# A change to a kernel

A Trainium2 kernel in raw Bass. Each change is traced through the code before it is run; then its result is given, and at the end why.

## The inputs

From the reference program:

~~~python
D_MODEL = 1024
BATCH = 1
SEQ = 512
DEPTH = 2
CHUNK = 64
N_A_LAYERS = DEPTH // 2
N_B_LAYERS = DEPTH - N_A_LAYERS
A_HEADS = 8
A_KEY_DIM = 128
A_VAL_DIM = D_MODEL // A_HEADS
A_FORGET_DIM = A_HEADS * A_KEY_DIM
A_IN_DIM = 2 * A_FORGET_DIM + 2 * D_MODEL
B_HEADS = 16
B_HEAD_DIM = D_MODEL // B_HEADS
B_DIM = B_HEADS * B_HEAD_DIM
B_PAST_CHUNKS = 8
B_BAND = (B_PAST_CHUNKS + 1) * CHUNK
REL_CLIP = 256
N_REL = REL_CLIP + CHUNK
FFN_DIM = -(-8 * D_MODEL // (3 * 256)) * 256
NORM_EPS = 1e-6
N_MOD = 6
MASK_VALUE = -1e30
MIN_FORGET = 1e-30
DEPTH_2 = 1
D_INNER = D_MODEL
M_WIDTH = D_INNER // 2
M_HEADS = 4
M_HEAD_DIM = M_WIDTH // M_HEADS
H_WIDTH = D_INNER - M_WIDTH
H_GROUPS = 8
HYENA_ORDER = 2
N_DIR = 2
CHUNK_2 = 128
FILTER_EMB = 33
FILTER_HIDDEN = 64
N_SIN = 3
DECAY_TARGET = 1e-2
FAST_DECAY_PCT = 0.3
SLOW_DECAY_PCT = 1.5
D_FF = 4 * D_MODEL
N_GATE = 2 * N_DIR * M_HEADS
EPS = 1e-6
OFF_MQ = 0
OFF_MK = OFF_MQ + M_WIDTH
OFF_HV = OFF_MK + M_WIDTH
def setup_inputs(seed=0):
    out = dict(first_inputs(seed))
    for name, value in second_inputs(seed + 1).items():
        if name != "x":
            out[name + "_2"] = value
    return out
def setup_inputs(seed=0):
    import zlib
    import numpy as np
    out = dict(_drawn_inputs(seed))
    spreads = {}
    factors = {'norm_mix': 6.774,
     'norm_ffn': 4.657,
     'a_out_norm': 7.838,
     'kv_norm': 8.0,
     'b_rel_bias': 2.927}
    for name, (base, spread) in spreads.items():
        noise = np.random.default_rng([zlib.crc32(name.encode()), seed]).standard_normal(out[name].shape)
        drawn = base * np.exp(spread * noise) if base else spread * noise
        out[name] = __import__('jax').numpy.asarray(drawn.astype(out[name].dtype))
    for name, factor in factors.items():
        out[name] = (out[name] * factor).astype(out[name].dtype)
    return out
~~~

## The kernel

This version passes the check below. Parts that the changes do not touch are left out, as marked.

~~~python
import math
from contextlib import ExitStack
import concourse.bass as bass
from concourse import mybir
F32 = mybir.dt.float32
F32R = mybir.dt.float32r
I8 = mybir.dt.int8
ALU = mybir.AluOpType
ACT = mybir.ActivationFunctionType
AX = mybir.AxisListType
P = 128
SEQ = 512
D = 1024
KC = D // P
TB = SEQ // P
SLOT = 2048
A_HEADS = 8
B_HEADS = 16
HD = D // B_HEADS
REL_CLIP = 256
CHUNK = 64
FFN = 2816
M_HEADS = 4
# ... lines 24 to 30 left out
MASK_VALUE = -1e30
# ... lines 32 to 44 left out
FFN_CH = FFN // P
MLP_CH = D_FF // P
FFN_G = FFN_CH // 2
# ... lines 48 to 53 left out
    def w(label, n, mods=0):
# ... lines 55 to 57 left out
    def one(label, i, mods=0):
# ... lines 59 to 63 left out
    for idx, (label, i) in enumerate(A_SLOTS):
# ... lines 65 to 99 left out
PAIR_STEPS = 10
HEAD_START = [16, 35, 46, 58, 70, 90, 101, 114, 125]
def plan_heads():
    at = {}
    for h in range(A_HEADS):
        first, gap = HEAD_START[h], HEAD_START[h + 1] - HEAD_START[h]
# ... lines 106 to 130 left out
SCALES = {SC1_0: (0, "norm_mix0"), SC2_0: (1, "norm_ffn0"), KSC: (2, "kv_norm"), SC1_1: (3, "norm_mix1"), SC2_1: (4, "norm_ffn1")}
MODS_MIX0, MODS_FFN0, MODS_OUT0, MODS_KV, MODS_ALL = range(5)
MOD_POINTS = [(M_DIRECT, 2), (M_POOLED, 5), (24, 6), (52, 13), (NM, NVMOD)]
assert sum(b <= W_AT[("fo0", 0)] - 1 for b in M_BEFORE) == 24
# ... lines 135 to 148 stand in the diff
                used[W_AT[slots[(i + 1) // (n // len(slots)) - 1]]] = events[0]
    def part(slot):
        events[0] += 1
        used[W_AT[slot]] = events[0]
    out("filt", 3, "dve")
    for o in (0, 1):
        out(f"taps{o}", 2 * TB, "dve")
        out(f"spec{o}", 4, "act", slots=[("spec", 2 * o)])
        out(f"spec{o}", 5, "act", slots=[("spec", 2 * o + 1)])
    for label, i in A_SLOTS:
# ... lines 159 to 173 left out
            if g:
                out(f"fo{layer}_{g - 1}", 8, "dve", 1, [(f"fo{layer}", g - 1)])
    ffn("0")
    out("kk", 8, "act", slots=[("kk", i) for i in range(4)])
# ... lines 178 to 185 stand in the diff
    part(("mv", 0))
    out("mv", 4, "act", slots=[("mv", 1)])
    out("mo", 4, "act", slots=[("mo", 0), ("mo", 1)])
    out("h2", 12, "dve", slots=[("h2", i) for i in range(6)])
    for o in (0, 1):
        for f in range(4):
            out(f"fa{o}_{f}", 1, "act", slots=[("dft", 4 * o)] if f == 3 else ())
            out(f"fb{o}_{f}", 1, "dve", slots=[("dft", 4 * o + 1)] if f == 3 else ())
        part(("dft", 4 * o + 2))
        out(f"iy{o}", 4, "dve", slots=[("dft", 4 * o + 3)])
    out("wo2", 8, "dve", slots=[("wo2", i) for i in range(4)])
    for g in range(MLP_G + 1):
        if g < MLP_G:
# ... lines 199 to 218 stand in the diff
def build(nc, A, stop=None):
    hi_ring, raw_ring = 2, 3
    ctx = ExitStack()
    with ctx:
# ... lines 223 to 226 left out
        bank = [ctx.enter_context(nc.psum_tensor(f"bank{i}", [P, SEQ], F32)) for i in range(8)]
# ... lines 228 to 230 left out
        u_hi = sb("u_hi", [P, KC, SEQ], F32R)
        u_lo = sb("u_lo", [P, KC, SEQ], F32R)
        g_hi = sb("g_hi", [P, NG, SEQ], F32R)
        g_lo = sb("g_lo", [P, NG, SEQ], F32R)
# ... lines 235 to 237 left out
        macc = sb("macc", [P, MRING, 256])
# ... lines 239 to 242 left out
        ident = sb("ident", [P, P])
# ... lines 244 to 247 left out
        scr = sb("scr", [P, 8, SEQ])
# ... lines 249 to 263 left out
        def view(ap, *dims):
            letters = "abcd"[:len(dims)]
            return ap.rearrange(f"p ({' '.join(letters)}) -> p {' '.join(letters)}", **dict(zip(letters, dims)))
        ar = Arena()
# ... lines 268 to 280 left out
        ar = Arena()
# ... lines 282 to 290 left out
        zf = scr[:, 2, :]
        ar = Arena()
        ff_s = view(ar(2 * SEQ), 2, SEQ)
        ff_h = view(ar(2 * SEQ), 2, SEQ)
        Facc = view(ar(KC * SEQ), KC, SEQ)
        ar = Arena()
        b_k = view(ar(KC * SEQ), KC, SEQ)
        b_q = view(ar(KC * SEQ), KC, SEQ)
# ... lines 299 to 310 stand in the diff
        m_v = view(ar(TB * HW), TB, HW)
        m_og = view(ar(M_HEADS * SEQ), M_HEADS, SEQ)
        m_w = view(ar(4 * 1280), 4, 1280)
        m_tri = view(ar(2 * P), 2, P)
        m_sel = view(ar(M_HEADS * P), M_HEADS, P)
        cv = view(ar(2 * SEQ), 2, SEQ)
# ... lines 317 to 328 left out
        ar = Arena(M_HEADS * SEQ)
# ... lines 330 to 342 left out
        product = sem("product")
        free = {"act": sem("out_free_act"), "dve": sem("out_free_dve")}
# ... lines 345 to 348 left out
        rel_in = [rel_in0, rel_in1]
        rel_ready, mask_ready, taps_in = sem("rel_ready"), sem("mask_ready"), sem("taps_in")
# ... lines 351 to 354 left out
        u_t, u_h, u_l = sem("u_t"), sem("u_h"), sem("u_l")
        g_h, g_l = sem("g_h"), sem("g_l")
# ... lines 357 to 362 left out
        at_s, at_sc, at_mx, at_e, at_p, at_tr, at_pt, at_o = (
            sem(x) for x in ("at_s", "at_sc", "at_mx", "at_e", "at_p", "at_tr", "at_pt", "at_o"))
# ... lines 365 to 385 left out
        def free_of(n):
            who, value = FREES[n]
            return free[who], value
        def used(label, i):
            return USED[W_AT[(label, i)]]
# ... lines 391 to 398 left out
        def finished(name, c):
            first = {"ffn0": "wo0", "kv": f"fo0_{FFN_G - 1}", "ffn1": "wo1", "final": f"fo1_{FFN_G - 1}", "post2": "wo2",
                     "mlp_post2": f"mout{MLP_G - 1}"}
            if name == "mix0":
                return x_in, 16
# ... lines 404 to 409 stand in the diff
            return ap.rearrange("p (n two m) -> p n two m", two=2, m=m)[:, :, 1, :]
        @block.sync
        def _(sp):
            sp.dma_start(vec[:, :], A["vec"]).then_inc(vec_in, 16)
            sp.dma_start(f_w1[0:FE, :], A["filt_w1"]).then_inc(filt_in, 16)
            sp.dma_start(f_z[0:FE, :], A["filt_z"]).then_inc(filt_in, 16)
            sp.dma_start(f_w2[0:FH, :, :], A["filt_w23"]).then_inc(filt_in, 16)
            where = []
            w = m = 0
            for s, item in enumerate(STREAM):
# ... lines 420 to 427 left out
                if item[0] == "W":
                    src = A["wts"][W_SOURCE[w]]
                    where.append(("W", w))
                    w += 1
                else:
                    src = A["wts"][M_SOURCE + m]
                    where.append(("M", m))
                    m += 1
                sp.dma_start(raw[s % raw_ring][:, :], src).then_inc(raw_in[s % raw_ring], 16)
            sp.wait_ge(h_upd, 24)
            sp.dma_start(A["out"].rearrange("(c p) t -> p c t", p=P), H[:, :, :]).then_inc(out_done, 16)
            sp.wait_ge(out_done, 16)
        @block.gpsimd
        def _(pl):
# ... lines 442 to 446 left out
            def sum_mods():
                pl.wait_ge(u_l, U_FFN0 + KC)
                for m in range(M_POOLED, NM):
                    s = M_STREAM[m]
                    src = raw[s % raw_ring]
# ... lines 452 to 458 left out
                    pl.tensor_tensor(macc[:, m % MRING, :], src[:, 0:256], src[:, 256:512], ALU.add).then_inc(m_pooled, 1)
# ... lines 460 to 463 left out
            pl.dma_start(f_w4[0:FH, :], A["filt_w4"]).then_inc(taps_in, 16)
            pl.dma_start(win, A["window"]).then_inc(taps_in, 16)
            pl.dma_start(f_bias[0:1, :], A["filt_bias"]).then_inc(taps_in, 16)
            pl.dma_start(ident[:, :], A["ident"]).then_inc(taps_in, 16)
            pl.dma_start(masks, A["masks"]).then_inc(mask_in, 16)
            pl.wait_ge(mask_in, 16)
# ... lines 470 to 484 stand in the diff
            pl.wait_ge(m_in, 32)
            def mask_of(h):
                for d in range(2):
                    pl.wait_ge(ml_w, 2 * h + d + 1)
                    for i in range(TB):
                        c = m_off[d][i] + (0 if d == 0 else i * P)
                        w = m_w[:, 2 * (h % 2) + d, c:c + P]
                        last = pl.tensor_tensor(w, w, m_tri[:, d, :], ALU.mult)
                    last.then_inc(ml_m, 1)
# ... lines 494 to 522 left out
        def _(pe):
            events = [0]
            def three(out, lh, ll, rh, rl, start, stop):
                pe.matmul(out, lh, rh, start=start, stop=False, skip_group_check=True)
                pe.matmul(out, lh, rl, start=False, stop=False, skip_group_check=True)
                return pe.matmul(out, ll, rh, start=False, stop=stop, skip_group_check=True)
            def complete(mm, n=None, slot=None):
                mm.then_inc(product, 1)
                events[0] += 1
# ... lines 532 to 540 stand in the diff
                return w, w_hi[w % hi_ring], w_lo[w % hi_ring]
            def mods(w):
                for m in range(M_DIRECT, NM):
                    if M_BEFORE[m] == w:
                        pe.wait_ge(*summed(m))
# ... lines 546 to 552 left out
            def direct_mod(m):
                s = M_STREAM[m]
                src = raw[s % raw_ring]
# ... lines 556 to 563 left out
            def wait_u(count):
                pe.wait_ge(u_l, count)
            def slot_std(label, i, first, count, nout=2, hook=None):
                w, hi, lo = weights(label, i)
                banks = [claim(first + j) for j in range(nout)]
                for k in range(KC):
                    wait_u(count + k + 1)
                    for j in range(nout):
                        c = k * 256 + j * P
                        mm = three(banks[j][:, :], hi[:, c:c + P], lo[:, c:c + P], u_hi[:, k, :], u_lo[:, k, :],
                                   k == 0, k == KC - 1)
                        if k == KC - 1:
                            complete(mm, first + j, w if j == nout - 1 else None)
                    if hook:
                        hook(k)
                mods(w)
            def slot_tok(label, i, first, count, hook=None):
                w, hi, lo = weights(label, i)
                for kk in range(4):
                    k = 4 * (i % 2) + kk
                    wait_u(count + k + 1)
# ... lines 585 to 591 stand in the diff
                        elif kk == 3 and j == 3:
                            complete(mm, slot=w)
                        if hook and j % 2:
                            hook(2 * kk + j // 2)
                mods(w)
            def slot_four(label, i, first, hi_src, lo_src, ready, start=True, stop=True):
                w, hi, lo = weights(label, i)
                if start:
                    for j in range(4):
                        claim(first + j)
                for k in range(4):
# ... lines 603 to 609 stand in the diff
                        elif k == 3 and j == 3:
                            complete(mm, slot=w)
                mods(w)
            def slot_out(label, g, first, gcount):
                w, hi, lo = weights(label, g)
                for j in range(8):
                    b = claim(first + j)
                    for k in range(2):
                        pe.wait_ge(g_l, gcount + 2 * g + k + 1)
# ... lines 619 to 650 left out
            for o in (0, 1):
# ... lines 652 to 661 left out
                first = FIRST[f"spec{o}"]
# ... lines 663 to 669 left out
                w, hi, lo = weights("spec", 2 * o + 1)
# ... lines 671 to 681 left out
            def gram_bank(j):
                if j >= 2:
                    who, value = gram_free(j - 2)
# ... lines 685 to 710 left out
            def head_out(h):
# ... lines 712 to 719 left out
                for t in range(TB):
                    pe.matmul(b[:, t * P:(t + 1) * P], v[:, t, :], a_p[:, h % 2, t, :], start=(t == 0), stop=False,
                              skip_group_check=True)
# ... lines 723 to 725 left out
                for t in (0, 1):
                    mm = pe.matmul(b[:, 256:512], v[:, t, :], a_off[:, 256 + t * 256:512 + t * 256], start=False, stop=(t == 1),
                                   skip_group_check=True)
# ... lines 729 to 755 left out
            def ffn(layer, ucount, gcount):
                for g in range(FFN_G + 1):
                    if g < FFN_G:
                        for i in (2 * g, 2 * g + 1):
                            slot_std(f"fi{layer}", i, FIRST[f"fi{layer}_{i}"], ucount)
                    if g:
                        slot_out(f"fo{layer}", g - 1, FIRST[f"fo{layer}_{g - 1}"], gcount)
            norm("ffn0")
            ffn("0", U_FFN0, G_FFN0)
            norm("kv")
            for i in range(4):
# ... lines 767 to 814 stand in the diff
            norm("pre2")
            slot_std("mgate", 0, FIRST["mgate"], U_PRE2, nout=1)
            for i in range(4):
                slot_std("mqk", i, FIRST["mqk"] + 2 * i, U_PRE2)
                if i == 1:
                    pe.wait_ge(mg_rows, 1)
                    for what in range(2):
                        for d in range(2):
                            for j in range(TB):
                                c = (what * 8 + d * TB + j) * M_HEADS
                                rows = (gs if what == 0 else gt)[0:M_HEADS, d, j * P:(j + 1) * P]
# ... lines 826 to 833 left out
            pe.wait_ge(free["act"], FREES[FIRST["mv"] + 3][1])
            pe.wait_ge(cv_q, 8)
            pe.wait_ge(free["act"], FREES[FIRST["mo"] + 3][1])
# ... lines 837 to 897 left out
            for c in (10, 11):
                pe.wait_ge(*free_of(FIRST["h2"] + c))
# ... lines 900 to 903 left out
            for o in (0, 1):
                (wa, hi_a, lo_a), (wb, hi_b, lo_b) = weights("dft", 4 * o), weights("dft", 4 * o + 1)
                for f in range(4):
                    for name, w, hi, lo in (("fa", wa, hi_a, lo_a), ("fb", wb, hi_b, lo_b)):
                        n = FIRST[f"{name}{o}_{f}"]
                        b = claim(n)
                        for k in range(4):
                            pe.wait_ge(g_l, G_Z[o] + k + 1)
# ... lines 912 to 936 left out
        def _(act):
            fed = [0]
            def feed(upto):
                while fed[0] <= min(upto, NW - 1):
# ... lines 941 to 943 left out
                    if w >= hi_ring:
                        act.wait_ge(product, USED[w - hi_ring])
                    act.activation(w_hi[w % hi_ring][:, :], raw[s % raw_ring][:, :], ACT.Copy).then_inc(hi_done, 1)
                    fed[0] += 1
            def ahead(label, i):
# ... lines 949 to 955 stand in the diff
                for c in chunks:
                    act.wait_ge(*finished(name, c))
                    if 8 * MAIN[name] + c >= 2:
                        act.wait_ge(sq_add, 8 * MAIN[name] + c - 1)
                    act.activation(sq[c % 2], src[:, c, :], ACT.Square).then_inc(sq_done, 1)
            def root(n):
                act.wait_ge(n_col, n + 1)
                scale = 1.0 / P if 1 <= n <= A_HEADS else 1.0 / D
                act.activation(rt[:, 0:TB], bank[6][:, 0:TB], ACT.Sqrt, bias=zcol[:, 1:2], scale=scale).then_inc(n_root, 1)
            def upper_u(name, count, shift, reuse, between=None):
                fp = FROM_NORM[name]
                for c in range(KC):
                    act.wait_ge(u_t, fp + c + 1)
                    act.wait_ge(product, reuse(c))
                    act.activation(u_hi[:, c, :], tn[c % 4], ACT.Identity, bias=shift(c)).then_inc(u_h, 1)
# ... lines 971 to 981 left out
            act.activation(lbt[:, 1, :], lbt[:, 0, :], ACT.Exp).then_inc(lb_e, 1)
            act.dma_start(H[:, :, :], A["x"].rearrange("(c p) t -> p c t", p=P)).then_inc(x_in, 16)
# ... lines 984 to 987 left out
            for o in (0, 1):
                for t in range(TB):
                    for x in (0, 1):
                        act.wait_ge(tap_done, 8 * o + 2 * t + x + 1)
                        src = tap[:, 2 * x + t % 2, :]
                        if o:
                            act.wait_ge(product, used("spec", 1))
                        if o == x:
                            act.activation(g_hi[:, t, :], src, ACT.Copy).then_inc(g_h, 1)
                        else:
                            act.activation(u_hi[:, t + 4 * o, :], src, ACT.Copy).then_inc(u_h, 1)
# ... lines 999 to 1003 left out
                first = FIRST[f"spec{o}"]
                def spectrum(f):
# ... lines 1006 to 1014 left out
                    else:
# ... lines 1016 to 1018 left out
                        src, scale = (b[0:1, :], 1.0 / (2 * SEQ)) if f == 0 else (spec_ny[0:1, :], 1.0)
# ... lines 1020 to 1038 left out
            def do(events):
                for kind, h, step in events:
                    if kind == "columns":
                        root(1 + h)
                    if kind == "out":
                        step = PAIR_STEPS
# ... lines 1045 to 1085 left out
            def split_y(heads):
                for h in heads:
                    act.wait_ge(a_gated, h + 1)
                    act.wait_ge(product, used("g0", 3))
                    act.activation(u_hi[:, h, :], a_y[:, h, :], ACT.Copy).then_inc(u_h, 1)
# ... lines 1091 to 1094 left out
            def ffn(layer, ucount, gcount, sg):
                ahead_done = 0
                for g in range(FFN_G + 1):
                    if g < FFN_G:
                        for i in (2 * g, 2 * g + 1):
                            n = FIRST[f"fi{layer}_{i}"]
                            ahead(f"fi{layer}", i)
                            if i >= 2:
                                act.wait_ge(*free_of(FIRST[f"fi{layer}_{i - 2}"] + 1))
                            act.activation(ff_s[:, i % 2, :], read(n)[:, :], ACT.Silu).then_inc(sg_done, 1)
                            act.wait_ge(*free_of(n + 1))
                            if g >= 2:
                                act.wait_ge(product, used(f"fo{layer}", g - 2))
                            act.activation(g_hi[:, (gcount + i) % NG, :], ff_h[:, i % 2, :], ACT.Copy).then_inc(g_h, 1)
# ... lines 1109 to 1115 left out
            modulated("kv", U_KV, KSC, KSH, lambda c: used("fi0", FFN_CH - 1))
            for i in range(4):
                ahead("kk", i)
                for j in (0, 1):
                    evacuate(FIRST["kk"] + 2 * i + j, b_k[:, 2 * i + j, :])
            for i in range(4):
                ahead("vv", i)
                if i % 2:
# ... lines 1124 to 1155 stand in the diff
            root(NORM["ffn1"])
            modulated("ffn1", U_FFN1, SC2_1, SH2_1, lambda c: used("wo1", 3))
            ffn("1", U_FFN1, G_FFN1, FFN_CH)
            squares("final", H)
            root(NORM["final"])
            squares("pre2", H)
            root(NORM["pre2"])
            plain("pre2", U_PRE2, "pre2", lambda c: used("fi1", FFN_CH - 1))
# ... lines 1164 to 1166 left out
            def query_key(c):
                act.wait_ge(*free_of(FIRST["mqk"] + c))
# ... lines 1169 to 1172 left out
            act.activation(gt[0:M_HEADS], gt[0:M_HEADS], ACT.Exp, scale=-1.0).then_inc(mg_e, 1)
            act.wait_ge(mg_e, 1)
            act.activation(gt[0:M_HEADS], gt[0:M_HEADS], ACT.Ln, bias=onec[0:M_HEADS, 0:1]).then_inc(mg_l, 1)
            for i in range(4):
# ... lines 1177 to 1183 left out
                if i == 2:
                    act.wait_ge(mg_tr, 1)
                    act.wait_ge(mg_cc, 1)
                    act.activation(m_em, bank[7][:, 32:64], ACT.Exp, scale=-1.0).then_inc(mg_cc, 1)
# ... lines 1188 to 1195 left out
            def weights_of(h):
                for d in range(2):
                    act.wait_ge(ml_a, 2 * h + d + 1)
                    w = m_w[:, 2 * (h % 2) + d, :]
                    act.activation(w, w, ACT.Exp, scale=-1.0).then_inc(ml_w, 1)
# ... lines 1201 to 1281 left out
            for g in range(MLP_G + 1):
                if g < MLP_G:
                    ahead("mi", g)
                    for i in (2 * g, 2 * g + 1):
                        n = FIRST[f"mi{g}"] + i % 2
                        if i >= 2:
                            act.wait_ge(*free_of(FIRST[f"mi{g - 1}"] + i % 2))
# ... lines 1289 to 1291 left out
                if g < MLP_G:
                    for i in (2 * g, 2 * g + 1):
                        n = FIRST[f"mi{g}"] + i % 2
                        act.wait_ge(*free_of(n))
                        if g >= 2:
                            act.wait_ge(product, used("mout", g - 2))
                        act.activation(g_hi[:, (G_MLP + i) % NG, :], ff_h[:, i % 2, :], ACT.Copy).then_inc(g_h, 1)
# ... lines 1299 to 1301 left out
        def _(dve):
# ... lines 1303 to 1308 left out
            def take_mods(point):
                sums, vectors = MOD_POINTS[point]
                dve.wait_ge(mod_sum, sums)
                for e in range(MOD_POINTS[point - 1][1] if point else 0, vectors):
                    b0 = VEC["mod_b0"][0] + e * KC
                    dve.tensor_tensor(modc[:, e * KC:(e + 1) * KC], bank[7][:, e * KC:(e + 1) * KC], vec[:, b0:b0 + KC],
                                      ALU.add).then_inc(mod_col, 1)
                    if e in SCALES:
                        idx, gain = SCALES[e]
                        dve.wait_ge(mod_col, e + 1)
                        dve.scalar_tensor_tensor(acol[:, idx * KC:(idx + 1) * KC], modc[:, e * KC:(e + 1) * KC], 1.0, vcols(gain),
                                                 ALU.add, ALU.mult).then_inc(acol_done, 1)
# ... lines 1321 to 1325 left out
                    dve.tensor_tensor(w_lo[w % hi_ring][:, :], raw[W_STREAM[w] % raw_ring][:, :], w_hi[w % hi_ring][:, :].bitcast(F32),
                                      ALU.subtract).then_inc(lo_done, 1)
                    fed[0] += 1
            def ahead(label, i):
# ... lines 1330 to 1336 stand in the diff
            def lower_g(n, src):
                dve.wait_ge(g_h, n + 1)
                dve.tensor_tensor(g_lo[:, n % NG, :], src, g_hi[:, n % NG, :].bitcast(F32), ALU.subtract).then_inc(g_l, 1)
            def add_square(name, c):
# ... lines 1341 to 1346 left out
                else:
                    dve.wait_ge(sq_add, 8 * k + c)
                    dve.tensor_tensor(ssum, ssum, sq[c % 2], ALU.add).then_inc(sq_add, 1)
# ... lines 1350 to 1352 left out
            def on_diagonal(dst, col):
                return dve.tensor_tensor(dst, ident[:, :].unsqueeze(1).broadcast_to((P, TB, P)),
                                         col.unsqueeze(2).broadcast_to((P, TB, P)), ALU.mult)
            def factors(n):
# ... lines 1357 to 1360 left out
                on_diagonal(diag, rc[:, 0:TB]).then_inc(n_diag, 1)
            def normalised(name, n, count, gain, shift=None):
# ... lines 1363 to 1365 left out
                def lower(c):
                    dve.wait_ge(u_h, count + c + 1)
                    hi = u_hi[:, c, :].bitcast(F32)
# ... lines 1369 to 1372 left out
                    ins.then_inc(u_l, 1)
                for c in range(KC):
                    if c >= 4:
                        dve.wait_ge(u_l, count + c - 3)
# ... lines 1377 to 1390 left out
            def sum_mod(m, k):
                s = M_STREAM[m]
                src, acc = raw[s % raw_ring], macc[:, m % MRING, :]
# ... lines 1394 to 1423 left out
            def lower_taps(o, t):
                for x in (0, 1):
                    src = tap[:, 2 * x + t % 2, :]
# ... lines 1427 to 1430 left out
            for o in (0, 1):
                for t in range(TB):
                    first = FIRST[f"taps{o}"] + 2 * t
# ... lines 1434 to 1537 left out
            def ffn(layer, gcount, sg, gate, mixer, after):
# ... lines 1539 to 1541 left out
                for g in range(FFN_G + 1):
                    if g < FFN_G:
                        for i in (2 * g, 2 * g + 1):
# ... lines 1545 to 1548 left out
                            dve.tensor_tensor(ff_h[:, i % 2, :], ff_s[:, i % 2, :], read(n + 1)[:, :], ALU.mult).then_inc(free["dve"], 1)
                    else:
                        lag(FFN_CH - 1)
                    if g:
                        if g == 1 and layer == "0":
                            take_mods(MODS_OUT0)
                        for c in range(KC):
                            before = FIRST[mixer] if g == 1 else FIRST[f"fo{layer}_{g - 2}"]
# ... lines 1557 to 1563 left out
            modulated("ffn0", NORM["ffn0"], U_FFN0, SC2_0, SH2_0)
            ffn("0", G_FFN0, 0, G2_0, "wo0", "kv")
            add_square("kv", KC - 1)
            factors(NORM["kv"])
            take_mods(MODS_KV)
            modulated("kv", NORM["kv"], U_KV, KSC, KSH)
            for label in ("kk", "vv"):
                for i in range(4):
# ... lines 1572 to 1613 stand in the diff
                    residual("wo1", c, G1_1, free_of(FIRST[f"fo0_{FFN_G - 1}"] + c))
                    if c:
                        add_square("ffn1", c - 1)
            add_square("ffn1", KC - 1)
            factors(NORM["ffn1"])
            modulated("ffn1", NORM["ffn1"], U_FFN1, SC2_1, SH2_1)
            ffn("1", G_FFN1, FFN_CH, G2_1, "wo1", "final")
# ... lines 1621 to 1631 left out
            def outer_taps(n, c, count):
# ... lines 1633 to 1636 left out
                dve.scalar_tensor_tensor(y[:, 0:SEQ - 1], b[:, 1:SEQ], vec[:, w + 40 + c:w + 40 + c + 1], y[:, 0:SEQ - 1],
                                         ALU.mult, ALU.add).then_inc(free["dve"], 1)
            ahead("mgate", 0)
            dve.wait_ge(*free_of(FIRST["mgate"]))
# ... lines 1641 to 1643 left out
            rows = [x[0:M_HEADS] for x in (gi, gf, gt, gs)]
# ... lines 1645 to 1648 left out
            for i in range(4):
# ... lines 1650 to 1652 left out
                if i == 0:
# ... lines 1654 to 1662 left out
                    dve.tensor_tensor(r_t, r_t, r_i, ALU.add).then_inc(mg_rows, 1)
# ... lines 1664 to 1832 left out
W_SOURCE, PACKED = [], []
# ... lines 1834 to 1838 left out
M_SOURCE = len(PACKED)
def pack(inputs):
# ... lines 1841 to 1889 left out
    def rows(w, g):
        return by_rows(w[256 * g:256 * (g + 1)], 2)
    def slot(label, i):
# ... lines 1893 to 1911 left out
        src = {"wo0": f["a_w_out"][0], "kk": kv[:, :D], "qq": f["b_w_q"][0], "wo1": f["b_w_o"][0], "mqk": w2, "mo": w2[:, 3072:],
# ... lines 1913 to 1949 left out
def kernel(**inputs):
# ... lines 1951 to 1954 left out
    arrays, A = {}, {}
    for name, a in pack(inputs).items():
        a = np.ascontiguousarray(a)
        arrays[f"in_{name}"] = a
        A[name] = nc.dram_tensor(f"in_{name}", a.shape, mybir.dt.from_np(a.dtype), kind="ExternalInput").ap()
    A["out"] = nc.dram_tensor("out", (D, SEQ), F32, kind="ExternalOutput").ap()
# ... lines 1961 to 1963 left out
~~~

## The check

Each version is built for the chip and then run in the instruction-level simulator with its race detector on. The run must end, and the outputs must be finite and agree with the reference within bounds. A version can fail by a data race, a semaphore race, a deadlock, NaN or inf, wrong values, a read of memory that it has not written, or a refusal by the build. The simulator fills memory that was never written with NaN and refuses most reads of bytes that still belong to an earlier tile.

## Change 1, to the kernel above

~~~diff
--- before.py
+++ after.py
@@ -135,14 +135,18 @@
 assert sum(b <= W_AT[("kk", 0)] for b in M_BEFORE) == 52
 def plan_outputs():
     first, ready, frees, used = {}, [], [], {}
+    places, before, last = [], [], {}
     count = {"act": 0, "dve": 0}
     events = [0]
-    def out(label, n, who, share=1, slots=()):
+    def out(label, n, who, share=1, slots=(), banks=None):
         first.setdefault(label, len(ready))
         for i in range(n):
             if i % share == 0:
                 count[who] += 1
             frees.append((who, count[who]))
+            places.append(banks[i % len(banks)] if banks else len(places) % 4)
+            before.append(last.get(places[-1]))
+            last[places[-1]] = len(places) - 1
             events[0] += 1
             ready.append(events[0])
             if slots and (i + 1) % (n // len(slots)) == 0:
@@ -178,8 +182,8 @@
     for i in (0, 1):
         part(("vv", 2 * i))
         out(f"vv{i}", 4, "act", slots=[("vv", 2 * i + 1)])
-    out("qq", 8, "act", slots=[("qq", i) for i in range(4)])
-    out("wo1", 8, "dve", slots=[("wo1", i) for i in range(4)])
+    out("qq", 8, "act", slots=[("qq", i) for i in range(4)], banks=(0, 1))
+    out("wo1", 8, "dve", slots=[("wo1", i) for i in range(4)], banks=(0, 1, 2, 3))
     ffn("1")
     out("mgate", 1, "act", slots=[("mgate", 0)])
     out("mqk", 8, "dve", slots=[("mqk", i) for i in range(4)])
@@ -199,20 +203,21 @@
             out(f"mi{g}", 2, "dve", 1, [("mi", g)])
         if g:
             out(f"mout{g - 1}", 8, "dve", 1, [("mout", g - 1)])
-    return first, ready, frees, used
-FIRST, READY, FREES, USED = plan_outputs()
+    return first, ready, frees, used, places, before
+FIRST, READY, FREES, USED, PLACE, BEFORE = plan_outputs()
 GRAM_PER_HEAD = 11
 def gram_free(j):
     h, i = divmod(j, GRAM_PER_HEAD)
     return ("dve", NLEV * h + i + 1) if i < NLEV else ("act", (GRAM_PER_HEAD - NLEV) * h + i - NLEV + 1)
+PAIRS = B_HEADS // 2
 NORM = {"mix0": 0, "ffn0": 9, "kv": 10, "ffn1": 11, "final": 12, "pre2": 13, "post2": 14, "mlp_pre2": 15, "mlp_post2": 16}
 MAIN = {"mix0": 0, "ffn0": 1, "kv": 2, "ffn1": 3, "final": 4, "pre2": 5, "post2": 6, "mlp_pre2": 7, "mlp_post2": 8}
-U_SPEC, U_MIX0, U_YA, U_FFN0, U_KV, U_MIX1, U_O, U_FFN1, U_PRE2 = 0, 8, 16, 24, 32, 40, 48, 56, 64
-U_Y = [72, 80]
-U_MIX2, U_MLP = 88, 96
-G_SPEC, G_FFN0, G_FFN1 = 0, 8, 8 + FFN_CH
-G_Z = [8 + 2 * FFN_CH, 12 + 2 * FFN_CH]
-G_MLP = 16 + 2 * FFN_CH
+U_SPEC, U_MIX0, U_YA, U_FFN0, U_KV, U_MIX1, U_O, U_FFN1, U_PRE2 = 0, 8, 16, 24, 32, 40, 48, 52, 60
+U_Y = [68, 76]
+U_MIX2, U_MLP = 84, 92
+G_SPEC, G_FFN0, G_O, G_FFN1 = 0, 8, 8 + FFN_CH, 12 + FFN_CH
+G_Z = [12 + 2 * FFN_CH, 16 + 2 * FFN_CH]
+G_MLP = 20 + 2 * FFN_CH
 NG = 4
 MRING = 6
 FROM_NORM = {"mix0": 0, "ffn0": 8, "kv": 16, "mix1": 24, "ffn1": 32, "pre2": 40, "mlp_pre2": 48}
@@ -299,12 +304,12 @@
         b_v = view(ar(TB * D), TB, D)
         b_T = view(ar(2 * SEQ), 2, SEQ)
         b_off = [0, 128, 384, 768]
-        b_s = [ar(1280), scr[:, 4:7, :].rearrange("p a b -> p (a b)")[:, 0:1280]]
-        b_pt = scr[:, 0:4, :]
-        b_mx = ar(8)
-        b_sm = ar(8)
-        b_rc = ar(8)
-        b_dg = view(ar(2 * TB * P), 2, TB, P)
+        b_s = [ar(1280), ar(1280), macc[:, :, :].rearrange("p a b -> p (a b)")[:, 0:1280]]
+        pt_row, pt_words = 384, 3 * 384 + SEQ
+        b_pt = [scr[:, :, :].rearrange("p a b -> p (a b)")[:, x * pt_words:(x + 1) * pt_words] for x in (0, 1)]
+        b_mx = ar(16)
+        b_sm = ar(16)
+        b_rc = ar(16)
         ar = Arena()
         m_qk = view(ar(8 * SEQ), 8, SEQ)
         m_h = m_qk[:, 0:M_HEADS, :]
@@ -404,6 +409,10 @@
             if name in ("pre2", "mlp_pre2"):
                 return h_upd, (0 if name == "pre2" else 8) + c + 1
             return free_of(FIRST[first[name]] + c)
+        def pair_event(h, j):
+            return 8 * (h // 2) + 2 * j + h % 2
+        def o_ready(pc):
+            return (g_l, G_O + pc + 1) if pc < 4 else (u_l, U_O + pc - 3)
         def left_half(ap, m):
             return ap.rearrange("p (n two m) -> p n two m", two=2, m=m)[:, :, 0, :]
         def right_half(ap, m):
@@ -470,15 +479,14 @@
             pl.tensor_copy(a_mask, masks.rearrange("p (l t) -> p l t", l=NLEV)).then_inc(mask_ready, 1)
             sum_mods()
             pl.wait_ge(*finished("kv", KC - 1))
-            for h in range(B_HEADS + 1):
-                if h < B_HEADS:
-                    if h >= 2:
-                        pl.wait_ge(at_sc, 4 * (h - 1))
-                    pl.dma_start(b_T[:, h % 2, :], A["rel"][h]).then_inc(rel_in[h % 2], 16)
-                if h:
-                    g = h - 1
-                    pl.wait_ge(rel_in[g % 2], 16 * (g // 2 + 1))
-                    pl.memset(b_T[0:CHUNK, g % 2, SEQ - CHUNK:SEQ], MASK_VALUE).then_inc(rel_ready, 1)
+            for h in range(B_HEADS):
+                if h >= 2:
+                    pl.wait_ge(at_sc, pair_event(h - 2, TB - 1) + 1)
+                pl.dma_start(b_T[:, h % 2, :], A["rel"][h]).then_inc(rel_in[h % 2], 16)
+                if h % 2:
+                    for g in (h - 1, h):
+                        pl.wait_ge(rel_in[g % 2], 16 * (g // 2 + 1))
+                        pl.memset(b_T[0:CHUNK, g % 2, SEQ - CHUNK:SEQ], MASK_VALUE).then_inc(rel_ready, 1)
             pl.wait_ge(*finished("final", KC - 1))
             pl.dma_start(m_tri, A["tri"]).then_inc(m_in, 16)
             pl.dma_start(m_sel[0:M_HEADS, :, :], A["sel"]).then_inc(m_in, 16)
@@ -532,9 +540,9 @@
                 assert n is None or READY[n] == events[0], (n, READY[n], events[0])
                 assert slot is None or USED[slot] == events[0], (slot, USED[slot], events[0])
             def claim(n):
-                if n >= 4:
-                    pe.wait_ge(*free_of(n - 4))
-                return bank[n % 4]
+                if BEFORE[n] is not None:
+                    pe.wait_ge(*free_of(BEFORE[n]))
+                return bank[PLACE[n]]
             def weights(label, i):
                 w = W_AT[(label, i)]
                 pe.wait_ge(lo_done, w + 1)
@@ -585,7 +593,7 @@
                     for j in range(4):
                         if k == 0:
                             claim(first + j)
-                        mm = three(bank[(first + j) % 4][:, :], u_hi[:, k, j * P:(j + 1) * P], u_lo[:, k, j * P:(j + 1) * P],
+                        mm = three(bank[PLACE[first + j]][:, :], u_hi[:, k, j * P:(j + 1) * P], u_lo[:, k, j * P:(j + 1) * P],
                                    hi[:, kk * 512:(kk + 1) * 512], lo[:, kk * 512:(kk + 1) * 512], k == 0, k == KC - 1)
                         if k == KC - 1:
                             complete(mm, first + j, w if j == 3 else None)
@@ -603,7 +611,7 @@
                     pe.wait_ge(*ready(k))
                     for j in range(4):
                         c = k * 512 + j * P
-                        mm = three(bank[(first + j) % 4][:, :], hi[:, c:c + P], lo[:, c:c + P], hi_src[:, k, :], lo_src[:, k, :],
+                        mm = three(bank[PLACE[first + j]][:, :], hi[:, c:c + P], lo[:, c:c + P], hi_src[:, k, :], lo_src[:, k, :],
                                    start and k == 0, stop and k == 3)
                         if k == 3 and stop:
                             complete(mm, first + j, w if j == 3 and i >= 0 else None)
@@ -767,48 +775,94 @@
                 slot_std("kk", i, FIRST["kk"] + 2 * i, U_KV)
             for i in range(4):
                 slot_tok("vv", i, FIRST[f"vv{i // 2}"], U_KV)
-            for i in range(4):
-                slot_std("qq", i, FIRST["qq"] + 2 * i, U_MIX1)
-            pe.wait_ge(free["act"], FREES[FIRST["qq"] + 7][1])
-            def scores(h):
-                for j in range(TB):
-                    if h:
-                        pe.wait_ge(at_sc, 4 * (h - 1) + j + 1)
-                    n = (j + 1) * P
+            def query_steps(i):
+                w, hi, lo = weights("qq", i)
+                banks = [claim(FIRST["qq"] + 2 * i + j) for j in range(2)]
+                for k in range(KC):
+                    wait_u(U_MIX1 + k + 1)
+                    for j in range(2):
+                        c = k * 256 + j * P
+                        mm = three(banks[j][:, :], hi[:, c:c + P], lo[:, c:c + P], u_hi[:, k, :], u_lo[:, k, :],
+                                   k == 0, k == KC - 1)
+                        if k == KC - 1:
+                            complete(mm, FIRST["qq"] + 2 * i + j, w if j else None)
+                    yield
+            def out_steps(i):
+                w, hi, lo = weights("wo1", i)
+                banks = [claim(FIRST["wo1"] + 2 * i + j) for j in range(2)]
+                for k in range(KC):
+                    pe.wait_ge(*o_ready(k))
+                    oh, ol = (x[:, (G_O + k) % NG, :] for x in (g_hi, g_lo)) if k < 4 else (x[:, k, :] for x in (u_hi, u_lo))
+                    for j in range(2):
+                        c = k * 256 + j * P
+                        mm = three(banks[j][:, :], hi[:, c:c + P], lo[:, c:c + P], oh, ol, k == 0, k == KC - 1)
+                        if k == KC - 1:
+                            complete(mm, FIRST["wo1"] + 2 * i + j, w if j else None)
+                    yield
+            def scores(g, j):
+                if j == 0:
+                    pe.wait_ge(*free_of(FIRST["qq"] + g))
+                n = (j + 1) * P
+                for h in (2 * g, 2 * g + 1):
+                    e = pair_event(h, j)
+                    if e >= 2:
+                        pe.wait_ge(at_sc, e - 1)
                     r = (h % 2) * HD
-                    pe.matmul(bank[j][:, 0:n], b_q[r:r + HD, h // 2, j * P:n], b_k[r:r + HD, h // 2, 0:n],
+                    pe.matmul(bank[2 + h % 2][:, 0:n], b_q[r:r + HD, g, j * P:n], b_k[r:r + HD, g, 0:n],
                               start=True, stop=True).then_inc(at_s, 1)
-            def turn(h):
-                pe.wait_ge(at_p, h + 1)
-                for j in range(TB):
-                    n = 4 * h + j
-                    if n >= 2:
-                        pe.wait_ge(at_pt, n - 1)
-                    for i in range(j + 1):
-                        c = b_off[j] + i * P
-                        mm = pe.matmul(bank[4 + j % 2][:, i * P:(i + 1) * P], b_s[h % 2][:, c:c + P], b_dg[:, h % 2, j, :],
-                                       start=True, stop=True)
-                    mm.then_inc(at_tr, 1)
-            def weighted(h):
-                pe.wait_ge(at_pt, 4 * (h + 1))
-                r = (h % 2) * HD
-                if h % 2 == 0 and h >= 4:
-                    pe.wait_ge(u_l, U_O + h // 2 - 1)
+            def turn(h, j):
+                n = 4 * h + j
+                pe.wait_ge(at_p, n + 1)
+                if n >= 2:
+                    pe.wait_ge(at_pt, n - 1)
+                for i in range(j + 1):
+                    c = b_off[j] + i * P
+                    mm = pe.transpose(bank[4 + j % 2][:, i * P:(i + 1) * P], b_s[h % 3][:, c:c + P], ident[:, :])
+                mm.then_inc(at_tr, 1)
+            def weighted(g):
+                pe.wait_ge(at_pt, 8 * (g + 1))
+                if g >= 2:
+                    pe.wait_ge(*o_ready(g - 2))
                 for i in range(TB):
-                    mm = pe.matmul(bank[6 + h // 2 % 2][r:r + HD, i * P:SEQ], b_v[:, i, h * HD:(h + 1) * HD], b_pt[:, i, i * P:SEQ],
-                                   start=(i == 0), stop=(i == 3), skip_group_check=True)
+                    for x in (0, 1):
+                        h = 2 * g + x
+                        c = i * pt_row + i * P
+                        mm = pe.matmul(bank[6 + g % 2][x * HD:(x + 1) * HD, i * P:SEQ], b_v[:, i, h * HD:(h + 1) * HD],
+                                       b_pt[x][:, c:c + SEQ - i * P], start=(i == 0), stop=(i == 3), skip_group_check=True)
                 mm.then_inc(at_o, 1)
+            for step in query_steps(0):
+                pass
             pe.wait_ge(mod_col, NVMOD)
             pe.wait_ge(*released(NORM["kv"]))
-            scores(0)
-            scores(1)
-            for h in range(B_HEADS):
-                turn(h)
-                if h + 2 < B_HEADS:
-                    scores(h + 2)
-                weighted(h)
-            for i in range(4):
-                slot_std("wo1", i, FIRST["wo1"] + 2 * i, U_O)
+            pe.wait_ge(*free_of(FIRST["vv1"] + 3))
+            steps = query_steps(1)
+            for j in range(TB):
+                scores(0, j)
+                next(steps)
+            for g in range(PAIRS):
+                if g in (1, 3):
+                    steps = query_steps(2 + g // 2)
+                if g == 6:
+                    steps = out_steps(0)
+                for j in range(TB):
+                    turn(2 * g, j)
+                    if g + 1 < PAIRS:
+                        scores(g + 1, j)
+                    if g < 5 or g == 6:
+                        next(steps)
+                if g in (0, 2, 4):
+                    assert next(steps, None) is None
+                for j in range(TB):
+                    turn(2 * g + 1, j)
+                    if g == 7 and j < 2:
+                        next(steps)
+                weighted(g)
+            for step in steps:
+                pass
+            pe.wait_ge(at_sc, 4 * B_HEADS)
+            for i in range(1, 4):
+                for step in out_steps(i):
+                    pass
             norm("ffn1")
             ffn("1", U_FFN1, G_FFN1)
             norm("final")
@@ -949,7 +1003,7 @@
                 feed(W_AT[(label, i)] + hi_ring - 1)
             def read(n):
                 act.wait_ge(product, READY[n])
-                return bank[n % 4]
+                return bank[PLACE[n]]
             def evacuate(n, dst, func=ACT.Copy, **kw):
                 act.activation(dst, read(n)[:, :], func, **kw).then_inc(free["act"], 1)
             def squares(name, src, chunks=range(KC)):
@@ -1124,32 +1178,47 @@
                     for j in range(TB):
                         evacuate(FIRST[f"vv{i // 2}"] + j, b_v[:, j, (i // 2) * 512:(i // 2 + 1) * 512])
             modulated("mix1", U_MIX1, SC1_1, SH1_1, lambda c: used("vv", 3))
-            for i in range(4):
-                ahead("qq", i)
-                for j in (0, 1):
-                    evacuate(FIRST["qq"] + 2 * i + j, b_q[:, 2 * i + j, :])
-            def exponential(h, j):
-                x = 4 * (h % 2) + j
-                act.wait_ge(at_mx, 4 * h + j + 1)
-                s = b_s[h % 2][:, b_off[j]:b_off[j] + (j + 1) * P]
-                act.activation(s, s, ACT.Exp, bias=b_mx[:, x:x + 1], accum_out=b_sm[:, x:x + 1]).then_inc(at_e, 1)
+            def queries(i):
+                for c in (2 * i, 2 * i + 1):
+                    evacuate(FIRST["qq"] + c, b_q[:, c, :])
+            def exponentials(g, j):
+                for h in (2 * g, 2 * g + 1):
+                    x = 4 * (h % 4) + j
+                    act.wait_ge(at_mx, pair_event(h, j) + 1)
+                    s = b_s[h % 3][:, b_off[j]:b_off[j] + (j + 1) * P]
+                    act.activation(s, s, ACT.Exp, bias=b_mx[:, x:x + 1], accum_out=b_sm[:, x:x + 1]).then_inc(at_e, 1)
+            def turned_weights(h, j):
+                act.wait_ge(at_tr, 4 * h + j + 1)
+                if h >= 2:
+                    act.wait_ge(at_o, h // 2)
+                a = (h % 2) * pt_words + j * P
+                rows = scr[:, :, :].rearrange("p a b -> p (a b)")[:, a:a + (j + 1) * pt_row]
+                src = bank[4 + j % 2][:, 0:(j + 1) * P].rearrange("p (i q) -> p i q", q=P)
+                act.activation(rows.rearrange("p (i r) -> p i r", r=pt_row)[:, :, 0:P], src, ACT.Copy).then_inc(at_pt, 1)
+            ahead("qq", 0)
+            queries(0)
+            ahead("qq", 1)
             for j in range(TB):
-                exponential(0, j)
-            for h in range(B_HEADS):
-                if h:
-                    act.wait_ge(at_o, h)
-                    if h % 2 == 0:
-                        pc = h // 2 - 1
-                        act.wait_ge(product, used("qq", 3))
-                        act.activation(u_hi[:, pc, :], bank[6 + pc % 2][:, :], ACT.Copy).then_inc(u_h, 1)
+                exponentials(0, j)
+            for g in range(PAIRS):
                 for j in range(TB):
-                    act.wait_ge(at_tr, 4 * h + j + 1)
-                    b = bank[4 + j % 2][:, 0:(j + 1) * P].rearrange("p (i q) -> p i q", q=P)
-                    act.activation(b_pt[:, 0:j + 1, j * P:(j + 1) * P], b, ACT.Copy).then_inc(at_pt, 1)
-                    if h + 1 < B_HEADS:
-                        exponential(h + 1, j)
-            act.wait_ge(at_o, B_HEADS)
-            act.activation(u_hi[:, 7, :], bank[7][:, :], ACT.Copy).then_inc(u_h, 1)
+                    turned_weights(2 * g, j)
+                    if g + 1 < PAIRS:
+                        exponentials(g + 1, j)
+                if g in (0, 2, 4):
+                    queries(1 + g // 2)
+                if g in (1, 3):
+                    ahead("qq", 2 + g // 2)
+                if g == 5:
+                    ahead("wo1", 0)
+                for j in range(TB):
+                    turned_weights(2 * g + 1, j)
+                act.wait_ge(at_o, g + 1)
+                if g < 4:
+                    act.activation(g_hi[:, (G_O + g) % NG, :], bank[6 + g % 2][:, :], ACT.Copy).then_inc(g_h, 1)
+                else:
+                    act.wait_ge(product, used("qq", 3))
+                    act.activation(u_hi[:, g, :], bank[6 + g % 2][:, :], ACT.Copy).then_inc(u_h, 1)
             for i in range(4):
                 ahead("wo1", i)
                 squares("ffn1", H, (2 * i, 2 * i + 1))
@@ -1330,7 +1399,7 @@
                 feed(W_AT[(label, i)] + hi_ring - 1)
             def read(n):
                 dve.wait_ge(product, READY[n])
-                return bank[n % 4]
+                return bank[PLACE[n]]
             def lower_u(n, k, src):
                 dve.wait_ge(u_h, n + 1)
                 dve.tensor_tensor(u_lo[:, k, :], src, u_hi[:, k, :].bitcast(F32), ALU.subtract).then_inc(u_l, 1)
@@ -1572,42 +1641,54 @@
                     ahead(label, i)
             take_mods(MODS_ALL)
             modulated("mix1", NORM["kv"], U_MIX1, SC1_1, SH1_1)
-            for i in range(4):
-                ahead("qq", i)
-            def scores(h):
-                def maximum(j):
-                    x = 4 * (h % 2) + j
-                    dve.wait_ge(at_sc, 4 * h + j + 1)
-                    dve.tensor_reduce(b_mx[:, x:x + 1], b_s[h % 2][:, b_off[j]:b_off[j] + (j + 1) * P], AX.X, ALU.max,
+            ahead("qq", 0)
+            def maxima(g, j):
+                for h in (2 * g, 2 * g + 1):
+                    x = 4 * (h % 4) + j
+                    dve.wait_ge(at_sc, pair_event(h, j) + 1)
+                    dve.tensor_reduce(b_mx[:, x:x + 1], b_s[h % 3][:, b_off[j]:b_off[j] + (j + 1) * P], AX.X, ALU.max,
                                       negate=True).then_inc(at_mx, 1)
-                dve.wait_ge(rel_ready, h + 1)
+            def scaled(g):
                 for j in range(TB):
                     n = (j + 1) * P
-                    dve.wait_ge(at_s, 4 * h + j + 1)
-                    if h >= 2:
-                        dve.wait_ge(at_tr, 4 * (h - 2) + j + 1)
-                    y = SEQ - P - j * P
-                    dve.scalar_tensor_tensor(b_s[h % 2][:, b_off[j]:b_off[j] + n], bank[j][:, 0:n], HD ** -0.5,
-                                             b_T[:, h % 2, y:y + n], ALU.mult, ALU.add).then_inc(at_sc, 1)
+                    for h in (2 * g, 2 * g + 1):
+                        if j == 0:
+                            dve.wait_ge(rel_ready, h + 1)
+                        dve.wait_ge(at_s, pair_event(h, j) + 1)
+                        if h >= 3:
+                            dve.wait_ge(at_tr, 4 * (h - 3) + j + 1)
+                        y = SEQ - P - j * P
+                        dve.scalar_tensor_tensor(b_s[h % 3][:, b_off[j]:b_off[j] + n], bank[2 + h % 2][:, 0:n], HD ** -0.5,
+                                                 b_T[:, h % 2, y:y + n], ALU.mult, ALU.add).then_inc(at_sc, 1)
                     if j:
-                        maximum(j - 1)
-                maximum(TB - 1)
-            scores(0)
-            scores(1)
-            def inverse_sums(h):
-                x = 4 * (h % 2)
-                dve.wait_ge(at_e, 4 * (h + 1))
+                        maxima(g, j - 1)
+                maxima(g, TB - 1)
+            def normalise(h):
+                x = 4 * (h % 4)
+                dve.wait_ge(at_e, pair_event(h, TB - 1) + 1)
                 link(dve.reciprocal(b_rc[:, x:x + 4], b_sm[:, x:x + 4]))
-                on_diagonal(b_dg[:, h % 2, :, :], b_rc[:, x:x + 4]).then_inc(at_p, 1)
-            inverse_sums(0)
-            for h in range(B_HEADS):
-                if h + 1 < B_HEADS:
-                    inverse_sums(h + 1)
-                if h + 2 < B_HEADS:
-                    scores(h + 2)
-                if h and h % 2 == 0:
-                    lower_u(U_O + h // 2 - 1, h // 2 - 1, bank[6 + (h // 2 - 1) % 2][:, :])
-            lower_u(U_O + 7, 7, bank[7][:, :])
+                for j in range(TB):
+                    s = b_s[h % 3][:, b_off[j]:b_off[j] + (j + 1) * P]
+                    dve.tensor_scalar(s, s, b_rc[:, x + j:x + j + 1], None, ALU.mult).then_inc(at_p, 1)
+            def lower_o(g):
+                if g < 4:
+                    lower_g(G_O + g, bank[6 + g % 2][:, :])
+                else:
+                    lower_u(U_O + g - 4, g, bank[6 + g % 2][:, :])
+            scaled(0)
+            ahead("qq", 1)
+            for g in range(PAIRS):
+                normalise(2 * g)
+                normalise(2 * g + 1)
+                if g + 1 < PAIRS:
+                    scaled(g + 1)
+                if g in (1, 3):
+                    ahead("qq", 2 + g // 2)
+                if g == 5:
+                    ahead("wo1", 0)
+                if g:
+                    lower_o(g - 1)
+            lower_o(PAIRS - 1)
             for i in range(4):
                 ahead("wo1", i)
                 for c in (2 * i, 2 * i + 1):
~~~

### Trace

1. Hunks in order.
- `plan_outputs`: gains `places`, `before`, `last`; `qq` on banks (0,1), `wo1` on (0,1,2,3); these become `PLACE`, `BEFORE`.
- Counters: `PAIRS`, `G_O`; `U_FFN1` and later shift by -4, `G_FFN1` and later by +4.
- Buffers: three `b_s` (the third in `macc`), two packed `b_pt` in `scr`, 16-wide `b_mx`/`b_sm`/`b_rc`, no `b_dg`.
- Helpers `pair_event`, `o_ready`.
- Pool: `b_T` loads by pairs.
- PE: `claim`, `slot_tok`, `slot_four` use the tables; `query_steps`, `out_steps`, `scores`, `turn`, `weighted` are rescheduled.
- ACT and DVE: `read`, then the attention loops.

2. Planner. The default place is `len(places) % 4`, taken before the append, so it equals the old `n % 4`. Only `qq` and `wo1` differ. `BEFORE` is the last user of the same bank, so the claims of `fi1` wait for the last `wo1` user of that bank. Product order remains qq0..3 then wo1 0..3, as PE runs them, so the `READY` and `USED` asserts hold.

3. Counters. O chunks 0..3 add four to `g_h`/`g_l`, and chunks 4..7 add four to `u_h`/`u_l`. `G_O` = 30, `G_FFN1` = 34, `G_Z` = 56 and 60, `G_MLP` = 64. `U_O` = 48, `U_FFN1` = 52, `U_PRE2` = 60. Each start equals the preceding start plus its count. Chunks 0..3 take ring slots 2,3,0,1; fi1 rewrites them only after fi1 products, which follow `wo1` on PE.

4. Space. The arena gives up 1024 words of `b_dg` and gains 1280 + 24, a growth of 280 words (1120 bytes) to 15920 words. The visible part of the next arena already reaches 15104 words, with lines 317-328 left out. The `Arena` limit is left out; no refusal can be shown.

5. `macc` as `b_s[2]`. Its 6*256 = 1536 words cover 1280. Does pooling still use it? DVE runs `take_mods(MODS_ALL)`, which waits for all mod sums, before `scaled(1)` first writes head 2. The old readers and writers are finished.

6. Packed weights. Block (i,j) is written at 384i+128j; the reader starts at `c = i * pt_row + i * P` = 512i for 512-128i words. Rows cover 0..512, 512..896, 1024..1280, 1536..1664 without overlap, and every word read was written, since i <= j. The largest intermediate slice ends at 1664+384+1536 = 3584, inside 4096. Both versions reach word 3328 of `scr`, so no part beyond the old end is touched.

7. Pool. For h=2 it waits `at_sc` 7, for h=3 `at_sc` 8, so the `b_T` slot has been read. The memsets for heads 0 and 1 follow both loads; each `rel_in` semaphore has one load in flight. `scaled(1)` needs `rel_ready` 4, obtainable after all eight events of pair 0.

8. Does `next(steps)` stop PE between scores while DVE is inside `scaled(0)`? PE issues `scores(0,0)` and then `weights("qq",1)`. DVE calls `ahead("qq",1)` only after `scaled(0)`. However `feed(W_AT[(label, i)] + hi_ring - 1)` makes `ahead("qq",0)` feed qq1 already, and of PE's products its ACT half needs only the use of vv3. No block. Likewise qq2 is fed by `ahead("qq",1)` after qq0, qq3 at g=1 after qq1, wo1/0 at g=3 after qq2, and wo1/1 at g=5 after qq3.

9. Dropped `mods(w)` in the step generators: are mod sums lost? `take_mods(MODS_ALL)` precedes the mix1 `u_l` that qq needs, so all modulation products must precede qq; nothing is left for qq or wo1.

10. Generator counts. Each has eight yields. qq1 takes four before the loop and four at g=0; qq2 at g=1,2; qq3 at g=3,4; the three asserts hold. `out_steps(0)` takes four at g=6, two at g=7, two afterwards. Its k=4,5 need `lower_o(4)`, `lower_o(5)`, which DVE issues at g=5,6. k=6,7 follow `weighted(7)`.

11. Query availability. `scores(2,0)` on PE at g=1 needs chunk 2, evacuated by ACT's `queries(1)` at g=0. `scores(6,0)` at g=5 needs `queries(3)` at ACT g=4. `query_steps(2)` claims banks 0,1 after `queries(1)`. These close.

12. `b_s[h % 3]`, middle trip g=2: `scaled(3)` writes heads 6 and 7. Head 6 takes slot 0, last head 3, with `at_tr` 12+j+1. Head 7 takes slot 1, last head 4, with `at_tr` 16+j+1. `turn(4,j)` precedes `scores(3,j)` on PE, and DVE's normalisation of 4 and 5 came earlier. No reader is overtaken.

13. Cycle test at that trip. `exponentials(3,j)` needs `maxima(3,j)`, issued after `scaled` row j+1, which needs `turn(4,j+1)` and `scores(3,j+1)`. `turn(4,j+1)` has n=16+j+1 and waits `at_pt` 16+j, which is `turned_weights(4,j-1)`, earlier on ACT. `scores` waits for the same bank's preceding event, already scaled. DVE finished `normalise(5)` from pair-2 exponentials of ACT's previous trip. No cycle.

14. Softmax hazards. `at_sc`, `at_mx`, `at_e` all advance as 8g+2j+x, matching `pair_event`. `normalise(0)` waits `at_e` 7 and `normalise(1)` 8. The reciprocal passes through `link`; each row raises `at_p` to 4h+j+1, as `turn` expects. Columns 4*(h%4) recur two pairs later, after `at_e` of the first use. The Trainium skill's VectorE page warns that program order alone does not protect a same-engine read-after-write; `maxima` waits on `at_sc`, which covers the new pairing.

15. PSUM. Scores use bank 2 for even heads and 3 for odd, so the row tiles at partitions 0 and 64 never share a bank. Before them PE waits for `vv1 + 3`, clearing banks 2,3. Transposes alternate 4,5 under `at_pt`. In `weighted`, two open groups share bank 6 or 7: does one `start` clear the other? The Trainium skill's PSUM page makes the zero region bank × written quadrants; partitions 0-63 and 64-127 are disjoint quadrants. Reuse waits `o_ready(g-2)`, raised after ACT's and then DVE's read. wo1/0 uses banks 0,1; wo1/1 uses 2,3 after `at_sc` 64.

16. New operands. `pe.transpose` takes fp32 `b_s`, fp32 `ident` and an fp32 bank; `ident` was loaded early and used in DVE's `on_diagonal`, upstream of PE's norms. `tensor_scalar` in place has an fp32 `[P,1]` scalar; both are legal. Chunk writes to `u_hi` 4..7 wait `used("qq", 3)`. ACT's reuse of `b_pt` waits `at_o` g, the previous pair.

17. Forecast: no failure follows from the printed lines. The riskiest new access is `scaled(g+1)` overwriting `b_s[h % 3]`, closed by `dve.wait_ge(at_tr, 4 * (h - 3) + j + 1)`. The remaining doubt is the unseen arena limit and other left-out lines. The version should pass.

Verdict before the run: it passes the check (chance of passing: 84 in 100).

### Result

The version passed the check. It also gave the right result on a Trainium2 chip.

## Why change 1 passed

A near version deadlocked:

~~~text
DeadlockException: Deadlock detected!
simulate(): machine quiescent with 53 timeline(s) still parked — deadlock:
  core 0 I-13999: parked on SemWait { wait: SyncWait { sync_type: semaphore, id: 161, ant_name: Some("at_mx"), wait_mode: sem_ge_imm, wait_value: Some(1), wait_reg: None }, receive_overhead_ns: 8 }
  core 0 I-17201: parked on SemWait { wait: SyncWait { sync_type: semaphore, id: 124, ant_name: Some("rel_ready"), wait_mode: sem_ge_imm, wait_value: Some(2), wait_reg: None }, receive_overhead_ns: 11 }
[cut]
~~~

From that version to this one:

~~~diff
--- before.py
+++ after.py
@@ -480,13 +480,12 @@
             sum_mods()
             pl.wait_ge(*finished("kv", KC - 1))
-            for h in range(B_HEADS + 1):
-                if h < B_HEADS:
-                    if h >= 2:
-                        pl.wait_ge(at_sc, pair_event(h - 2, TB - 1) + 1)
-                    pl.dma_start(b_T[:, h % 2, :], A["rel"][h]).then_inc(rel_in[h % 2], 16)
-                if h:
-                    g = h - 1
-                    pl.wait_ge(rel_in[g % 2], 16 * (g // 2 + 1))
-                    pl.memset(b_T[0:CHUNK, g % 2, SEQ - CHUNK:SEQ], MASK_VALUE).then_inc(rel_ready, 1)
+            for h in range(B_HEADS):
+                if h >= 2:
+                    pl.wait_ge(at_sc, pair_event(h - 2, TB - 1) + 1)
+                pl.dma_start(b_T[:, h % 2, :], A["rel"][h]).then_inc(rel_in[h % 2], 16)
+                if h % 2:
+                    for g in (h - 1, h):
+                        pl.wait_ge(rel_in[g % 2], 16 * (g // 2 + 1))
+                        pl.memset(b_T[0:CHUNK, g % 2, SEQ - CHUNK:SEQ], MASK_VALUE).then_inc(rel_ready, 1)
             pl.wait_ge(*finished("final", KC - 1))
             pl.dma_start(m_tri, A["tri"]).then_inc(m_in, 16)
~~~

The place most easily broken is the hand-over of `b_T` between Pool and DVE. `scaled(0)` now interleaves heads 0 and 1. After event 0, DVE meets `dve.wait_ge(rel_ready, h + 1)` for head 1, so it needs `rel_ready` 2 when `at_sc` is only 1.

The near version masked head 0 in trip h=1 and head 1 only in trip h=2, after `pl.wait_ge(at_sc, pair_event(h - 2, TB - 1) + 1)`, which is `at_sc` 7. Pool waited for 7, DVE for the memset behind that wait. The message fits: one instruction is parked on `rel_ready` 2, and one on `at_mx` 1, likely ACT's first exponential, since `maxima(0, 0)` stands behind row 1. Pool's own parked wait is not among the printed lines, but the code fixes it.

In this version `if h % 2:` and `for g in (h - 1, h):` issue both memsets in trip h=1, before any `at_sc` wait. Later, `rel_ready` 4 needs loads 2 and 3, behind `at_sc` 7 and 8, both supplied by pair 0 alone. Likewise pair g needs only pair g-1.

The deciding rule comes from the code: a wait must not stand ahead of the increment that its own fulfilment needs. The kernel before the change finished all four rows of one head before the next, so masking one head at a time sufficed there.

The trace in hindsight. The forecast was right. Step 7 decided it: it found the waits 7 and 8, both first memsets after both loads, and `rel_ready` 4 obtainable from pair 0. Step 17 ranked the `b_s[h % 3]` reuse as riskiest instead; steps 12 and 13 closed that correctly, but the near version broke at step 7's place. The passing result settles step 4's doubt about the unseen arena limit. It also bears out steps 5, 8 and 9 for this version, which rested on left-out lines for the pooling, the stream order and the modulation sums.

To carry over. When a consumer is changed to interleave two heads per row, check that the producer releases both heads before it waits for any progress that needs the pair; run its first three trips with real semaphore values.
